# A change to a kernel

A Trainium2 kernel in raw Bass. Each change is traced through the code before it is run; then its result is given, and at the end why.

## The inputs

From the reference program:

~~~python
D_MODEL = 1024
BATCH = 1
SEQ = 1024
DEPTH = 1
HEAD_DIM = 64
N_HEADS = 4
BRANCH_W = N_HEADS * HEAD_DIM
N_BRANCH = 4
Q_BLOCK = 128
CMP_BLOCK = 32
SEL_BLOCK = 64
SEL_TOPK = 16
NSA_WINDOW = 512
SWA_WINDOW = 128
SWA_KV_HEADS = 2
RET_CHUNK = 128
RMS_EPS = 1e-6
LN_EPS = 1e-5
NEG_INF = -1e30
TINY = 1e-30
FORCED_SCORE = 1e4
IN_WIDTHS = (
    BRANCH_W, 6 * HEAD_DIM, 3 * N_HEADS, BRANCH_W,
    BRANCH_W, SWA_KV_HEADS * HEAD_DIM, SWA_KV_HEADS * HEAD_DIM, BRANCH_W,
    BRANCH_W, BRANCH_W, BRANCH_W, BRANCH_W,
    BRANCH_W, BRANCH_W, BRANCH_W, BRANCH_W,
)
IN_W = sum(IN_WIDTHS)
IN_OFFSETS = tuple(int(v) for v in np.cumsum(IN_WIDTHS)[:-1])
D_MIX = D_MODEL
D_CONF = D_MIX // 4
D_ATT = D_MIX // 4
D_SC = D_MIX // 4
D_POOL = D_MIX - D_CONF - D_ATT - D_SC
N_ATT_HEADS = D_ATT // HEAD_DIM
CONF_KERNEL = 31
SC_KERNEL = 3
POOL_WINDOWS = (2, 4, 8, 16)
N_POOL_GROUPS = len(POOL_WINDOWS)
POOL_GROUP_DIM = D_POOL // N_POOL_GROUPS
D_FF = 4 * D_MODEL
def setup_inputs(seed=0):
    out = dict(first_inputs(seed))
    for name, value in second_inputs(seed + 1).items():
        if name != "x":
            out[name + "_2"] = value
    return out
def setup_inputs(seed=0):
    import zlib
    import numpy as np
    out = dict(_drawn_inputs(seed))
    spreads = {}
    factors = {'b_ada': 3.53,
     'norm_g': 3.641,
     'cmp_pos': 8.0,
     'sink': 200.0,
     'b_forget_2': 8.0,
     'conf_ln_g_2': 3.643,
     'conf_ln_b_2': 21.35,
     'pool_scale_2': 2.775,
     'g_ple_pre_2': 5.764}
    for name, (base, spread) in spreads.items():
        noise = np.random.default_rng([zlib.crc32(name.encode()), seed]).standard_normal(out[name].shape)
        drawn = base * np.exp(spread * noise) if base else spread * noise
        out[name] = jnp.asarray(drawn.astype(out[name].dtype))
    for name, factor in factors.items():
        out[name] = (out[name] * factor).astype(out[name].dtype)
    return out
~~~

## The kernel

This version passes the check below. Parts that the changes do not touch are left out, as marked.

~~~python
from contextlib import ExitStack
import numpy as np
import concourse.bass as bass
from concourse import mybir
ALU = mybir.AluOpType
ACT = mybir.ActivationFunctionType
F32 = mybir.dt.float32
F32R = mybir.dt.float32r
BF16 = mybir.dt.bfloat16
I32 = mybir.dt.int32
AX = mybir.AxisListType.X
P = 128
S = 1024
D = 1024
NC = D // P
NB = S // P
H = 4
DH = 64
BW = H * DH
HALF = 512
# ... lines 21 to 25 left out
QSCALE = DH ** -0.5
# ... lines 27 to 65 left out
BLOCK_OFF = [P * int(v) for v in np.cumsum([0] + BLOCK_LEN)]
# ... lines 67 to 71 left out
def weight(ev):
    if ev[0] == "soft":
        u, first, n = ev[1:]
# ... lines 75 to 82 left out
    for n, ev in enumerate(dense):
# ... lines 84 to 114 left out
    _, half, j = STICK[s]
# ... lines 116 to 133 left out
        ev = dense_part_events([br + "z0", br + "z1"])
# ... lines 135 to 177 left out
    for ev in TIMELINE:
# ... lines 179 to 217 left out
def build(nc, xT, pT, wstream, wada, vecs, tables, rtables, cw1, cw2, wpw, wpool, out):
    with ExitStack() as ctx:
# ... lines 220 to 225 left out
        def sem(name):
            return ctx.enter_context(nc.semaphore(name))
# ... lines 228 to 246 left out
        sbuf = [at("sbuf%d" % i, 145 + 4 * i, [P, S]) for i in range(2)]
        pbuf = [at("pbuf%d" % i, 153 + 4 * i, [P, S]) for i in range(2)]
# ... lines 249 to 258 left out
        brv = at("brv", 177, [P, 2, NB, P])
        dq = at("dq", 64, [P, 2, S])
        dk = at("dk", 72, [P, 2, S])
        dv = at("dv", 80, [P, 2, NB, P])
        dt_ = at("dt", 88, [P, 2, NB, P])
# ... lines 264 to 267 left out
        ada2 = [at("ada20", 129, [P, 8, HALF]), at("ada21", 161, [P, 8, HALF])]
        ada_sum = [at("ada_sum%d" % i, kib, [P, D]) for i, kib in enumerate((186, 190, 153))]
        acc2 = at("acc2", 161, [P, S])
# ... lines 271 to 273 left out
        cacc = at("cacc", 64, [P, 2, S])
# ... lines 275 to 279 left out
        sx = at("sx", 92, [P, S])
# ... lines 281 to 283 left out
        def small(name, shape, dt=F32):
            n = int(np.prod(shape[1:])) * (2 if dt == BF16 else 4)
            t = at(name, small_at[0], shape, dt)
            small_at[0] += (n + 31) // 32 * 32 / 1024
            return t
        vec = small("vec", [P, NVEC])
        identb = small("identb", [P, P], BF16)
        upb = small("upb", [P, P], BF16)
        lowb = small("lowb", [P, P], BF16)
        csil = small("csil", [P, 8])
        mod = small("mod", [P, 24])
        gmul = small("gmul", [P, 8])
        nsink = small("nsink", [P, 4])
        fgp = small("fgp", [P, 8])
        nmx = small("nmx", [P, 4])
        den = small("den", [P, 4])
        esk = small("esk", [P, 4])
        fac = small("fac", [P, 4])
        token = small("token", [P, 2])
# ... lines 303 to 308 stand in the diff
        assert base + small_at[0] * 1024 <= 229344, small_at[0]
        cw2s = at("cw2s", 185, [DH, CMP_W2])
        wpws = at("wpws", 186, [P, 2, BW])
        wpls = at("wpls", 188, [P, 2, P])
        def t_(name, a=0, n=None):
            o, w = TABLES[name]
            return tab[:, o + a:o + (w if n is None else a + n)]
# ... lines 316 to 319 left out
        ps4 = psum("ps4", [P, S])
        ps6 = psum("ps6", [P, HALF])
        ps7 = psum("ps7", [P, HALF])
        psb = [ps4[:, 0:HALF], ps4[:, HALF:S]]
        skz = [psb[0], psb[1], ps6]
        res_dram = nc.dram_tensor("res_dram", [P, NC, S], F32, kind="Internal").ap()
        small_in, x_in, raw_in, rtab_in = (sem(n) for n in ("small_in", "x_in", "raw_in", "rtab_in"))
        ada_in = [[sem("ada_in%d%d" % (i, half)) for half in range(2)] for i in range(3)]
        cmp_in, xres_in, res_out, res_in, p_in, pw_in, out_done = (
            sem(n) for n in ("cmp_in", "xres_in", "res_out", "res_in", "p_in", "pw_in", "out_done"))
        x_lo2, pq_done, pq_used, tq_done, tq_added, n2_t, res_odd, turned = (
            sem(n) for n in ("x_lo2", "pq_done", "pq_used", "tq_done", "tq_added", "n2_t", "res_odd", "turned"))
        w_hi, w_lo, tile_done = sem("w_hi"), sem("w_lo"), sem("tile_done")
        slot_free = [sem("slot_free0"), sem("slot_free1")]
        x_hi, x_lo, x_src = sem("x_hi"), sem("x_lo"), sem("x_src")
        y_src, y_hi, y_lo = sem("y_src"), sem("y_hi"), sem("y_lo")
        u_src, u_hi, u_lo = sem("u_src"), sem("u_hi"), sem("u_lo")
        prod_done, sum_done = sem("prod_done"), sem("sum_done")
        csil_done, mod_mm, mod_done, masks_done = sem("csil_done"), sem("mod_mm"), sem("mod_done"), sem("masks_done")
        chunk_ready, sq_done, sq_added, nsum, nstd, nrstd = (
            sem(n) for n in ("chunk_ready", "sq_done", "sq_added", "nsum", "nstd", "nrstd"))
        dve_chain, act_chain, pool_chain = sem("dve_chain"), sem("act_chain"), sem("pool_chain")
        s_scores, s_biased, s_negmax, s_exp, s_pt, s_ptsb, s_out, s_norm, s_esk = (
            sem(n) for n in ("s_scores", "s_biased", "s_negmax", "s_exp", "s_pt", "s_ptsb", "s_out", "s_norm", "s_esk"))
        r_s, r_st, r_qx, r_state, r_o, r_y, r_sq, r_var, ret_done = (
            sem(n) for n in ("r_s", "r_st", "r_qx", "r_state", "r_o", "r_y", "r_sq", "r_var", "ret_done"))
        k_z, k_abs, k_log, k_sp, k_sum, k_r, k_a, k_mask, k_o, k_y = (
            sem(n) for n in ("k_z", "k_abs", "k_log", "k_sp", "k_sum", "k_r", "k_a", "k_mask", "k_o", "k_y"))
        c_pos, c_h, c_hs, c_kv, c_kvs, c_s, c_sb, c_e, c_p, c_t, c_tb, c_o, c_y = (
            sem("c_%s" % n) for n in ("pos", "h", "hs", "kv", "kvs", "s", "sb", "e", "p", "t", "tb", "o", "y"))
        f_x, f_abs, f_log, f_c, f_ct, f_ci, f_bc, f_cb = (
            sem("f_%s" % n) for n in ("x", "abs", "log", "c", "ct", "ci", "bc", "cb"))
        conf_done, m_mean, m_cent, m_sq, m_var, m_std, m_hat, m_silu, m_pw, m_pool, m_pool_in, sc_done, pl_in, pl_done = (
            sem(n) for n in ("conf_done", "m_mean", "m_cent", "m_sq", "m_var", "m_std", "m_hat", "m_silu", "m_pw",
                             "m_pool", "m_pool_in", "sc_done", "pl_in", "pl_done"))
# ... lines 355 to 360 stand in the diff
        def wait_evacuated(eng, name, extra=0):
            g = TILE[name] + extra
            eng.wait_ge(slot_free[g % 2], g // 2 + 1)
# ... lines 364 to 384 left out
        mix_sources = [(4, scy[:, 0, :]), (5, scy[:, 1, :]), (2, pbuf[0][:]), (3, pbuf[1][:]),
                       (6, ply[:, 0, :]), (7, ply[:, 1, :]), (0, cu[:, 0, :]), (1, cu[:, 1, :])]
        def query_ids(u, first, count):
            ids = [QID[v] for v in ((u, u + 1) if u == first else (u + 1,)) if v < first + count and v in QFIRST]
# ... lines 389 to 394 left out
        def _(sp):
# ... lines 396 to 404 left out
            def load_weights(b):
# ... lines 406 to 408 left out
                src = wstream[BLOCK_OFF[b]:BLOCK_OFF[b] + P * n].rearrange("(p n) -> p n", p=P)
                sp.dma_start(raw[:, 0:n], src).then_inc(raw_in, 16)
            load_weights(0)
            sp.dma_start(rtab[:], rtables).then_inc(rtab_in, 16)
            for half in range(2):
                sp.dma_start(ada2[half][:], wada[2][:, :, half * HALF:(half + 1) * HALF]).then_inc(ada_in[2][half], 16)
            for ev in TIMELINE:
# ... lines 416 to 425 left out
                elif ev[0] == "norm2":
                    for n in range(NC):
                        sp.wait_ge(chunk_ready, n + 1)
                        sp.dma_start(res_dram[:, n, :], mm[:, n, :]).then_inc(res_out, 16)
                elif ev[0] == "mix":
                    sp.wait_ge(pl_done, 2)
# ... lines 432 to 449 left out
        def _(pe):
            mm_ = nc.tensor.matmul
# ... lines 452 to 466 left out
            def dense(b, part):
# ... lines 468 to 493 left out
                else:
# ... lines 495 to 502 left out
                    for j, (w, x) in enumerate(((w_h, uhi), (w_h, ulo), (w_l, uhi))):
                        for half in range(2):
                            o = mm_(slot[(g + t) % 2][:, half * HALF:(half + 1) * HALF], w[:, kc, t, :],
                                    x[:, kc, half * HALF:(half + 1) * HALF],
# ... lines 507 to 509 left out
            def turn(name):
# ... lines 511 to 515 left out
                for tb in range(NB):
                    o = nc.tensor.transpose(slot[g % 2][:, tb * rows:(tb + 1) * rows], z[0:rows, tb * P:(tb + 1) * P],
                                            t_("ident")[0:rows, 0:rows])
                o.then_inc(tile_done, 1)
            def ytrans(g, n):
                wait_slot(g)
                for tb in range(NB):
# ... lines 523 to 545 stand in the diff
                        wait_evacuated(pe, "turned Dt1")
                        wait_evacuated(pe, "Dk1")
                        wait_evacuated(pe, "Dk0")
                        pe.wait_ge(mod_done, 2)
                    if n >= 2:
                        pe.wait_ge(r_st, n - 1)
                    for h in (0, 2, 1, 3):
# ... lines 553 to 555 left out
                        o = mm_(psb[n % 2][:, h * P:(h + 1) * P], dk[r0:r0 + DH, h // 2, n * P:(n + 1) * P],
                                dq[r0:r0 + DH, h // 2, n * P:(n + 1) * P], start=True, stop=True)
                    if n >= 1:
                        pe.wait_ge(r_state, min(n, NB - 1))
                    if n < NB - 1:
                        for h in range(H):
                            r0 = DH * (h % 2)
                            o = mm_(ps6[r0:r0 + DH, (h // 2) * DH:(h // 2 + 1) * DH],
# ... lines 564 to 566 left out
                if n >= 1:
# ... lines 568 to 574 left out
                    for h in (0, 2, 1, 3):
# ... lines 576 to 578 left out
                        oo = ps7[:, h * DH:(h + 1) * DH]
                        o = mm_(oo, sbuf[m % 2][:, h * P:(h + 1) * P], dv[:, h // 2, m, r0:r0 + DH],
                                start=True, stop=m == 0)
                        if m >= 1:
                            o = mm_(oo, pbuf[m % 2][r0:r0 + DH, (h // 2) * P:(h // 2 + 1) * P],
                                    rst[r0:r0 + DH, m, h // 2, :], start=False, stop=True)
                    o.then_inc(r_o, 1)
            def transposes(m, bi):
# ... lines 587 to 590 left out
                for c in range(4 * bi, min(nb, 4 * bi + 4)):
                    o = nc.tensor.transpose(ps6[:, (c - 4 * bi) * P:(c - 4 * bi + 1) * P],
                                            sring[m % 3][:, c * P:(c + 1) * P], t_("ident"))
                o.then_inc(s_pt, 1)
            def soft(u, first, count):
# ... lines 596 to 618 left out
                if u < first + count:
# ... lines 620 to 639 left out
                    for c0 in range(0, w, HALF):
# ... lines 641 to 646 left out
                        if ph == "FGT" and c1 == w:
                            o = mm_(ps4[:, w - P:w], identb[:], upb[:], start=False, stop=True,
                                    skip_group_check=True)
# ... lines 650 to 653 left out
            def stick(s):
# ... lines 655 to 668 left out
                if 2 <= s < NSTICK + 2:
# ... lines 670 to 672 left out
                    first = j == 4 * half + 3
                    pe.wait_ge(k_sp, m + 1)
                    o = mm_(skz[m % 3][:, c0:HALF], t_("tri"), skt[m % 4][:, c0:HALF], start=False, stop=first,
                            skip_group_check=True)
# ... lines 677 to 681 left out
                if s >= 3:
# ... lines 683 to 689 left out
                    for i in range(c0 // P, 4):
                        qb = 4 * half + i
                        o = mm_(ps7[:, qb * DH:(qb + 1) * DH], ska[m % 2][:, i * P:(i + 1) * P],
                                brv[:, h // 2, j, DH * (h % 2):DH * (h % 2) + DH],
                                start=(half == 0 and j == 3 and i == 3), stop=(half == 1 and j == 0 and i == 3),
                                skip_group_check=True)
# ... lines 696 to 755 left out
            def modulation(t):
                pe.wait_ge(ada_acc, {1: 1, 0: 2, 2: 3}[t])
                for n in range(NC):
                    o = mm_(ps6[:, 8 * t + n:8 * t + n + 1], ada_sum[t][:, n * P:(n + 1) * P], t_("ones", 0, 1),
# ... lines 760 to 764 left out
            for ev in TIMELINE:
# ... lines 766 to 772 left out
                elif ev[0] == "ytrans":
                    if ev[2] == 0:
                        if ev[1] == "D":
# ... lines 776 to 785 left out
                elif ev[0] == "soft":
                    if ev[2] == U_FGT and ev[1] < U_FGT + NFGT and unit(ev[1])[2] == 0:
# ... lines 788 to 792 left out
                        for half in range(2):
                            o = mm_(psb[half], t_("ident")[0:4, h:h + 1].to_broadcast([4, P]), ct[0:4, half * HALF:(half + 1) * HALF],
# ... lines 795 to 797 left out
                    soft(ev[1], ev[2], ev[3])
                elif ev[0] == "stick":
                    stick(ev[1])
                elif ev[0] == "cmp":
# ... lines 802 to 818 stand in the diff
                        ytrans(TILE["yE%d" % n], n)
                    pe.wait_ge(pw_in, 32)
                    pe.wait_ge(pl_done, 2)
                    for t in range(2):
                        if t:
                            pe.wait_ge(m_pool_in, 1)
                        for half in range(2):
                            o = mm_(psb[half], wpls[:, t, :], ply[:, t, half * HALF:(half + 1) * HALF],
# ... lines 827 to 829 left out
                    for t in range(2):
                        pe.wait_ge(conf_done, 2)
                        for half in range(2):
                            o = mm_(psb[half], t_("ones"), cacc[:, t, half * HALF:(half + 1) * HALF],
                                    start=t == 0, stop=t == 1)
# ... lines 835 to 844 stand in the diff
                            pe.wait_ge(m_pw_in, 1)
                        for t in range(2):
                            for half in range(2):
                                o = mm_(psb[half], wpws[:, t, n * P:(n + 1) * P],
                                        cacc[:, t, half * HALF:(half + 1) * HALF], start=t == 0, stop=t == 1)
                        o.then_inc(m_pw, 1)
        @block.scalar
        def _(act):
# ... lines 853 to 858 left out
            def split_wide(k, src):
                nc.scalar.activation(xhi[:, k, :], src, ACT.Copy).then_inc(x_hi, 1)
            def square(k, j, n, src):
                if n == 0:
                    act.wait_ge(nsum, k)
                if n >= 3:
                    act.wait_ge(sq_added, 7 * j + n - 2)
                dst = pbuf[0] if n == 0 else sbuf[n % 2]
                nc.scalar.activation(dst[:], src, ACT.Square).then_inc(sq_done, 1)
            def chunk_square(j, n, src):
                if n < 2 and j:
                    act.wait_ge(nsum, (0, 4, 5, 6)[j])
                if n >= 2:
# ... lines 872 to 881 stand in the diff
                if name[0] in "DBCAE" and name[1] in "qk" and name[2:] in ("0", "1"):
                    wait_tile(act, g)
                    t = int(name[2])
                    q = name[1] == "q"
                    dst = ((dq if q else dk) if name[0] == "D" else (brq if q else brk))[:, t, :]
                    nc.scalar.activation(dst, slot[g % 2][:], ACT.Copy,
                                         scale=QSCALE if q else 1.0).then_inc(slot_free[g % 2], 1)
# ... lines 889 to 933 left out
                elif name[0] == "o":
# ... lines 935 to 937 left out
                    if n >= 3:
                        act.wait_ge(tq_added, n - 2)
                    nc.scalar.activation((acc2 if n == 0 else sqr2[n % 2])[:], mm[:, n, :], ACT.Square,
                                         scale=v_("final_g", n, 1)).then_inc(tq_done, 1)
                elif name == "Ef":
# ... lines 943 to 946 left out
                    nc.scalar.activation(cb[0:4, :], cb[0:4, :], ACT.Exp, scale=-1.0).then_inc(act_chain, 1)
                    act.wait_ge(act_chain, NSTICK + 1)
                    nc.scalar.activation(cb[0:4, :], cb[0:4, :], ACT.Ln, bias=1.0).then_inc(f_log, 1)
# ... lines 950 to 999 left out
            def soft(u, first, count):
# ... lines 1001 to 1010 left out
                if u < first + count:
                    ph, h, i, lo, nb = unit(u)
                    act.wait_ge(s_negmax, u + 1)
                    if ph == "SWA":
                        nc.scalar.activation(esk[:, u % 4:u % 4 + 1], v_("sink", h, 1), ACT.Exp,
                                             bias=nmx[:, u % 4:u % 4 + 1]).then_inc(s_esk, 1)
                    w = nb * P
                    nc.scalar.activation(sring[u % 3][:, 0:w], sring[u % 3][:, 0:w], ACT.Exp,
                                         bias=nmx[:, u % 4:u % 4 + 1],
                                         accum_out=den[:, u % 4:u % 4 + 1]).then_inc(s_exp, 1)
            def stick(s):
                if 2 <= s < NSTICK + 2:
# ... lines 1023 to 1027 left out
                    nc.scalar.activation(ska[m % 2][:, c0:HALF], skz[m % 3][:, c0:HALF], ACT.Exp).then_inc(k_a, 1)
                if s < NSTICK:
# ... lines 1030 to 1032 left out
                    nc.scalar.activation(t, t, ACT.Exp, scale=-1.0).then_inc(act_chain, 1)
                    act.wait_ge(act_chain, s + 1)
                    nc.scalar.activation(t, t, ACT.Ln, bias=1.0).then_inc(k_log, 1)
# ... lines 1036 to 1041 left out
            for ev in TIMELINE:
# ... lines 1043 to 1054 left out
                elif ev[0] == "retnorm":
                    act.wait_ge(r_var, 1)
                    nc.scalar.activation(st32[:, 2, :], st32[:, 1, :], ACT.Sqrt, bias=t_("eps5"),
                                         scale=1.0 / DH).then_inc(r_sq, 1)
                elif ev[0] == "soft":
                    if ev[2] == U_FGT and ev[1] < U_FGT + NFGT and unit(ev[1])[2] == 0:
                        h = unit(ev[1])[1]
                        act.wait_ge(f_bc, h + 1)
                        nc.scalar.activation(cb[:], ps4[:], ACT.Copy).then_inc(f_cb, 1)
# ... lines 1064 to 1085 left out
                elif ev[0] == "cmp":
                    if ev[1] == 1:
                        act.wait_ge(c_h, 1)
                        nc.scalar.activation(hsil[:, 0:NCMP], psb[0][0:DH, 0:NCMP], ACT.Silu).then_inc(c_hs, 1)
                        nc.scalar.activation(hsil[:, NCMP:].rearrange("p (a c) -> p a c", a=4),
                                             psb[1][0:DH, 0:NCMP].unsqueeze(1).to_broadcast([DH, 4, NCMP]), ACT.Silu
# ... lines 1092 to 1094 left out
                        nc.scalar.activation(vc4[:], ps7[:, 0:DH], ACT.Copy).then_inc(c_kvs, 1)
                    elif ev[1] == 2:
                        act.wait_ge(c_sb, 1)
                        nc.scalar.activation(sbuf[0][:], sbuf[0][:], ACT.Exp).then_inc(c_e, 1)
                    elif ev[1] == 3:
                        for half in range(2):
                            act.wait_ge(c_t, half + 1)
                            nc.scalar.activation(pbuf[1][:, half * HALF:(half + 1) * HALF], ps6[:], ACT.Copy
                                                 ).then_inc(c_tb, 1)
                elif ev[0] == "fprep":
                    act.wait_ge(f_ct, 1)
                    nc.scalar.activation(flat(ci), ps7[:, 0:4 * NB], ACT.Copy).then_inc(f_ci, 1)
                elif ev[0] == "norm1":
                    std(0)
                    act.wait_ge(mod_mm, 1)
                    for n in range(NC):
                        act.wait_ge(x_src, n + 1)
                        split_wide(n, mm[:, n, :])
                elif ev[0] == "split_merged":
                    wait_tile(act, LAST_USE[1])
                    for n in range(NC):
                        act.wait_ge(sum_done, 16 + n + 1)
                        split_wide(n, mm[:, n, :])
# ... lines 1118 to 1125 stand in the diff
                        split_wide(n, res[:, n, :])
                elif ev[0] in ("norm3", "norm4"):
                    k = 3 if ev[0] == "norm3" else 5
                    if k == 5:
# ... lines 1130 to 1139 left out
                    for n in range(NC):
                        act.wait_ge(x_src, 16 + 8 * (k == 5) + n + 1)
# ... lines 1142 to 1148 left out
                elif ev[0] == "mix":
# ... lines 1150 to 1153 left out
                    for t in range(2):
                        act.wait_ge(mix_src, 1 + t)
                        split_wide(2 + t, pbuf[t][:])
                    for t in range(2):
                        act.wait_ge(mix_src, 3 + t)
                        split_wide(6 + t, ply[:, t, :])
                    for t in range(2):
# ... lines 1161 to 1168 stand in the diff
                                             scale=v_("ln_g", t, 1)).then_inc(m_silu, 1)
                    for t in range(2):
                        act.wait_ge(mix_src, 5 + t)
                        split_wide(t, cu[:, t, :])
        @block.gpsimd
        def _(pool):
# ... lines 1175 to 1180 left out
            def split_wide(v, pos, k, src):
                if pos % 2:
                    pool.wait_ge(x_hi, 8 * v + pos + 1)
                    tt(xlo[:, k, :], src, xhi[:, k, :].bitcast(F32), ALU.subtract).then_inc(x_lo, 1)
            def add_square(j, n):
                if n:
# ... lines 1187 to 1189 left out
                    tt(pbuf[0][:], pbuf[0][:], sbuf[n % 2][:], ALU.add).then_inc(sq_added, 1)
            def split_narrow(n, src):
                pool.wait_ge(y_hi, n + 1)
                tt(ylo[:, n % 2, :], src, yhi[:, n % 2, :].bitcast(F32), ALU.subtract).then_inc(y_lo, 1)
# ... lines 1194 to 1200 left out
            def link(ins):
                chain[0] += 1
                ins.then_inc(pool_chain, 1)
                pool.wait_ge(pool_chain, chain[0])
            def window_sums(t):
                v = (sx, su)[t]
# ... lines 1207 to 1210 left out
                else:
                    pool.wait_ge(pl_done, 1)
                src = v
                for step in range(1 + 2 * t + 1):
                    last = step == 2 * t + 1
                    sh = 1 << step
                    dst = zs[step % 2]
# ... lines 1218 to 1223 left out
                    src = dst
            split_weights(0)
            for ev in TIMELINE:
                if ev[0] == "dense":
# ... lines 1228 to 1230 left out
                    if last_part(ev):
# ... lines 1232 to 1235 left out
                        elif name[0] == "o":
                            n = int(name[1])
                            add_square(0, n)
                            if n:
                                pool.wait_ge(tq_done, n + 1)
                                if n > 1:
                                    pool.wait_ge(tq_added, n - 1)
                                tt(acc2[:], acc2[:], sqr2[n % 2][:], ALU.add).then_inc(tq_added, 1)
# ... lines 1244 to 1263 left out
                elif ev[0] == "ret" and 1 <= ev[1] < NB:
                    n = ev[1]
                    if n == 1:
# ... lines 1267 to 1269 left out
                        pool.wait_ge(napplied, 1)
# ... lines 1271 to 1274 left out
                elif ev[0] == "stick":
# ... lines 1276 to 1283 left out
                    if 0 <= m < NSTICK:
# ... lines 1285 to 1298 left out
                        tt(skl[(m + 1) % 2][:, c0:HALF], skl[m % 2][:, c0:HALF], skt[m % 4][:, c0:HALF],
                           ALU.add).then_inc(k_sum, 1)
                elif ev[0] in ("norm1", "split_merged"):
                    for n in range(NC):
                        split_wide(int(ev[0] != "norm1"), n, n, mm[:, n, :])
# ... lines 1304 to 1316 left out
                elif ev[0] == "mix":
                    for pos, (k, src) in enumerate(mix_sources):
                        split_wide(3, pos, k, src)
        @block.vector
        def _(dve):
            v = nc.vector
            chain = [0]
            def link(ins):
                chain[0] += 1
                ins.then_inc(dve_chain, 1)
# ... lines 1327 to 1335 stand in the diff
                if j == 0:
                    dve.wait_ge(res_in, 16 * NC)
                for n in range(NC):
# ... lines 1339 to 1342 left out
            def applied(k, s_, n):
                dve.wait_ge(s_, n)
                if k:
                    dve.wait_ge(napplied, k)
                v.tensor_copy(token[:, 0:1], token[:, 1:2]).then_inc(napplied, 1)
            def copy_out(name, dst, extra=0):
                g = TILE[name] + extra
                wait_tile(dve, g)
                v.tensor_copy(dst, slot[g % 2][:]).then_inc(slot_free[g % 2], 1)
            def evacuate(b):
                kind, name = BLOCKS[b]
                g = TILE[name]
                if name[0] in "DBCA" and name[1] == "m":
# ... lines 1356 to 1358 left out
                    dst = mm[:, n, :] if r == 0 else zs[0][:]
                    v.tensor_tensor(dst, slot[(g + 1) % 2][:], zs[0][:], ALU.mult
# ... lines 1361 to 1367 left out
                elif name == "Ef":
# ... lines 1369 to 1371 left out
                    link(v.memset(pbuf[1][0:4, :], 1.0))
                    dve.wait_ge(f_log, 1)
                    link(v.scalar_tensor_tensor(out=pbuf[0][0:4, :], in0=ct[0:4, :], scalar=0.0, in1=cb[0:4, :],
                                                op0=ALU.min, op1=ALU.subtract))
                    v.tensor_tensor_scan(ct[0:4, :], pbuf[1][0:4, :], pbuf[0][0:4, :], 0.0, ALU.mult, ALU.add
# ... lines 1377 to 1403 left out
                elif name in ("Ep0", "Ep1"):
# ... lines 1405 to 1407 left out
                    for r0, z in ((0, zs[0]), (DH, zs[1])):
# ... lines 1409 to 1414 left out
                        if r0:
                            ins.then_inc(pl_done, 1)
# ... lines 1417 to 1445 left out
            def turn(name):
                g, t = TILE["turned " + name], int(name[2])
                wait_tile(dve, g)
                if name[1] == "v":
                    dst = (dv if name[0] == "D" else brv)[:, t, :, :].rearrange("p b n -> p (b n)")
# ... lines 1451 to 1458 left out
            def split_wide(v_, pos, k, src):
                if pos % 2 == 0:
                    dve.wait_ge(x_hi, 8 * v_ + pos + 1)
                    v.tensor_tensor(xlo[:, k, :], src, xhi[:, k, :].bitcast(F32), ALU.subtract).then_inc(x_lo2, 1)
            def soft(u, first, count):
# ... lines 1464 to 1480 left out
                def factor(step):
# ... lines 1482 to 1491 left out
                    elif step == (2 if ph == "SWA" else 1):
                        v.reciprocal(f, d).then_inc(s_fac, 1)
# ... lines 1494 to 1496 left out
                if u < first + count:
# ... lines 1498 to 1506 left out
                    else:
                        o = (NB - 1 - ui + ulo_) * P
                        v.scalar_tensor_tensor(out=sring[u % 3][:, 0:w], in0=t_("dist", o, w), scalar=SLOPES[uh],
                                               in1=ps4[:, 0:w], op0=ALU.mult, op1=ALU.add).then_inc(s_biased, 1)
# ... lines 1511 to 1521 left out
            def stick(s):
# ... lines 1523 to 1541 left out
                if s >= 3 and STICK[s - 3][1:] == (1, 0):
# ... lines 1543 to 1546 left out
                    v.tensor_copy(ytok[:, :, h * DH:(h + 1) * DH],
                                  ps7[:].rearrange("p (b d) -> p b d", b=NB)).then_inc(k_y, 1)
            def retention(n):
                if n < NB:
# ... lines 1551 to 1555 left out
                    v.tensor_tensor(sbuf[n % 2][:, 0:HALF], psb[n % 2], dtab, ALU.mult).then_inc(r_st, 1)
# ... lines 1557 to 1571 left out
                if n >= 1:
                    m = n - 1
                    dve.wait_ge(r_o, m + 1)
                    v.tensor_copy(ytok[:, m, :], ps7[:, 0:BW]).then_inc(r_y, 1)
            def retention_norm():
# ... lines 1577 to 1580 left out
                dve.wait_ge(r_y, NB)
# ... lines 1582 to 1623 left out
            link(v.tensor_copy(identb[:], t_("ident")))
# ... lines 1625 to 1628 left out
            def ada_products(t, tiles):
                for kc, parts in enumerate(tiles):
                    for cols, src, loaded in parts:
                        dve.wait_ge(ada_in[t][loaded], 16)
                        dst = ada_sum[t][:, cols]
# ... lines 1634 to 1650 left out
            for ev in TIMELINE:
# ... lines 1652 to 1662 left out
                elif ev[0] == "gate_mod":
                    ada_products(2, [[(slice(half * HALF, (half + 1) * HALF), ada2[half][:, kc, :], half)
# ... lines 1665 to 1683 left out
                elif ev[0] == "conv":
# ... lines 1685 to 1687 left out
                    if k == 0:
                        wait_evacuated(dve, "Eca%d" % t)
                        link(v.tensor_scalar(cacc[:, t, :], cu[:, t, :], v_("dw", 31 * t + 30, 1), None, ALU.mult))
                    if k < 30:
                        ins = v.scalar_tensor_tensor(out=cacc[:, t, sh:S], in0=cu[:, t, 0:S - sh], scalar=w,
                                                     in1=cacc[:, t, sh:S], op0=ALU.mult, op1=ALU.add)
# ... lines 1694 to 1696 left out
                            ins.then_inc(conf_done, 1)
                elif ev[0] == "norm1":
                    rstd(0)
                    dve.wait_ge(mod_done, 1)
# ... lines 1701 to 1707 stand in the diff
                            split_wide(0, n - 1, n - 1, mm[:, n - 1, :])
                    applied(0, x_src, 8)
                elif ev[0] == "split_merged":
# ... lines 1711 to 1733 stand in the diff
                    post, pre = ("g_mix_post", "g_mlp_pre") if k == 3 else ("g_mlp_post", "g_ple_pre")
                    add_residual(k, (k - 3) // 2, post)
                    applied(k, t_ready, 8 * (k - 1) // 2)
                    rstd(k + 1)
                    for n in range(NC + 1):
                        if n < NC:
                            wait_residual(dve, (k - 3) // 2, n)
                            scaled(mm[:, n, :], res[:, n, :], v_(pre, n, 1), x_src)
                        if n:
                            split_wide(4 if k == 3 else 5, n - 1, n - 1, mm[:, n - 1, :])
                    applied(k + 1, x_src, 24 + 4 * (k - 3))
                elif ev[0] == "norm5":
                    add_residual(7, 2, "g_ple_post")
                elif ev[0] == "mix":
                    split_wide(3, 0, 4, scy[:, 0, :])
                    dve.wait_ge(s_norm, 128)
                    for t in range(2):
                        g = TILE["yE%d" % t]
                        wait_tile(dve, g)
                        v.tensor_copy(pbuf[t][:], slot[g % 2][:]).then_inc(slot_free[g % 2], 1)
                        wait_evacuated(dve, "yE%d" % t)
                        v.tensor_copy(token[:, 0:1], token[:, 1:2]).then_inc(mix_src, 1)
                    split_wide(3, 2, 2, pbuf[0][:])
                    for t in range(2):
                        dve.wait_ge(m_pool, t + 1)
                        v.tensor_scalar(ply[:, t, :], ps4[:], v_("pool_scale", t, 1), None, ALU.mult
                                        ).then_inc(m_pool_in, 1)
                        dve.wait_ge(m_pool_in, t + 1)
                        v.tensor_copy(token[:, 0:1], token[:, 1:2]).then_inc(mix_src, 1)
                    split_wide(3, 4, 6, ply[:, 0, :])
                    dve.wait_ge(m_mean, 1)
                    for t in range(2):
# ... lines 1766 to 1774 stand in the diff
                        dve.wait_ge(m_pw_in, t + 1)
                        v.tensor_copy(token[:, 0:1], token[:, 1:2]).then_inc(mix_src, 1)
                    split_wide(3, 6, 0, cu[:, 0, :])
def tables():
# ... lines 1779 to 1787 left out
    put("ident", p == c)
# ... lines 1789 to 1791 left out
    put("ones", 1.0)
    put("up", np.where(c > p, NEG, 0.0))
    put("low", np.where(c > p, 0.0, NEG))
    i = np.arange(NB * NCMP)[None, :]
# ... lines 1796 to 1801 left out
    put("eps6", 1e-6)
# ... lines 1803 to 1814 left out
def pack_weights(inp):
    w1, w2 = inp["w_in"][0], inp["w_in_2"][0]
    wm, wb, wo = inp["w_merge"][0], inp["w_br"][0], inp["w_out"][0]
    bi = {"A": 0, "B": 1, "C": 2, "D": 3}
# ... lines 1819 to 1836 left out
        elif name in ("Bk0", "Bk1"):
# ... lines 1838 to 1847 left out
        elif name[0] in "ox":
# ... lines 1849 to 1920 left out
~~~

## The check

Each version is built for the chip and then run in the instruction-level simulator with its race detector on. The run must end, and the outputs must be finite and agree with the reference within bounds. A version can fail by a data race, a semaphore race, a deadlock, NaN or inf, wrong values, a read of memory that it has not written, or a refusal by the build. The simulator fills memory that was never written with NaN and refuses most reads of bytes that still belong to an earlier tile. The race detector takes semaphore waits and drains, with what follows from them, as order. Queue order serves between TensorE's matmuls and transposes, except in the row-tile case below; on another engine it does not order a compute instruction's write after an earlier compute instruction's read, whatever the distance. It also counts as data races, when nothing orders them, two engines on one PSUM bank and 32-partition quadrant, reads included; two matmuls from different row tiles of one tiling mode into one bank and quadrant; and two Pool instructions in which different Q7 cores both read or both write the same 16 partitions, the cores being counted from each operand's start partition. A wait on an engine's compute instruction covers its earlier compute instructions. Most reads of SBUF or PSUM bytes last written under another tensor's name are refused, padding included.

## Change 1, to the kernel above

~~~diff
--- before.py
+++ after.py
@@ -303,6 +303,8 @@
         gates = small("gates", [P, NB, 12])
         st32 = small("st32", [P, 4, 32])
         ci = small("ci", [P, NB, 4])
+        rms = small("rms", [P, 2, NB])
+        rrms = small("rrms", [P, 2, NB])
         kct = small("kct", [P, NCMP])
         vc4 = small("vc4", [P, DH])
         hsil = small("hsil", [DH, 5 * NCMP])
@@ -355,6 +357,7 @@
         pe_order = sem("pe_order")
         kh_done, kl_done, qh_done, ql_done, ada_acc, s_fac = (
             sem(n) for n in ("kh_done", "kl_done", "qh_done", "ql_done", "ada_acc", "s_fac"))
+        nrow, m_rstd, m_row = sem("nrow"), sem("m_rstd"), sem("m_row")
         res_added, t_ready, napplied, mix_src, m_pw_in = (
             sem(n) for n in ("res_added", "t_ready", "napplied", "mix_src", "m_pw_in"))
         nblocks = len(BLOCKS)
@@ -523,23 +526,34 @@
                     o = nc.tensor.transpose(slot[g % 2][:, tb * P:(tb + 1) * P], ytok[:, tb, n * P:(n + 1) * P],
                                             t_("ident"))
                 o.then_inc(tile_done, 1)
-            def column_sum(k, acc, added, n):
+            def square_sums(place, src, first, last):
+                for tb in range(NB):
+                    o = mm_(ps7[:, place * NB + tb:place * NB + tb + 1], src[:, tb * P:(tb + 1) * P],
+                            t_("ones", 0, 1), start=first and tb == 0, stop=last and tb == NB - 1,
+                            skip_group_check=True)
+                return o
+            def column_sum(k, acc, added, n, place=0):
                 pe.wait_ge(added, n)
-                pe.wait_ge(nstd, k)
-                for half in range(2):
-                    o = mm_(psb[half], t_("ones"), acc[:, half * HALF:(half + 1) * HALF], start=True, stop=True)
-                o.then_inc(nsum, 1)
+                if place == 0:
+                    pe.wait_ge(nstd, k)
+                square_sums(place, acc, place == 0, True).then_inc(nsum, 1)
             def chunk_sums(k, j):
                 if k:
                     pe.wait_ge(nstd, k)
                 for n in range(NC):
                     pe.wait_ge(pq_done, 8 * j + n + 1)
-                    for half in range(2):
-                        o = mm_(psb[half], t_("ones"), sbuf[n % 2][:, half * HALF:(half + 1) * HALF],
-                                start=n == 0, stop=n == 7)
+                    o = square_sums(0, sbuf[n % 2], n == 0, n == NC - 1)
                     if n < 7:
                         o.then_inc(pq_used, 1)
                 o.then_inc(nsum, 1)
+            def broadcast(k, place=0):
+                pe.wait_ge(nrstd, k + 1)
+                if k:
+                    pe.wait_ge(napplied, k)
+                for tb in range(NB):
+                    o = mm_(ps4[:, tb * P:(tb + 1) * P], rrms[:, place, tb:tb + 1].to_broadcast([P, P]),
+                            t_("ident"), start=True, stop=True)
+                o.then_inc(nrow, 1)
             def retention(n):
                 if n < NB:
                     if n == 0:
@@ -802,17 +816,26 @@
                     compress(ev[1])
                 elif ev[0] == "fprep":
                     forget_prep(ev[1])
+                elif ev[0] == "norm1":
+                    broadcast(0)
                 elif ev[0] == "norm2":
                     column_sum(1, pbuf[0], sq_added, 7)
-                    column_sum(2, acc2, tq_added, 7)
+                    column_sum(2, acc2, tq_added, 7, 1)
+                    broadcast(1, 1)
+                    broadcast(2)
                 elif ev[0] == "norm3":
                     column_sum(3, pbuf[0], sq_added, 14)
+                    broadcast(3)
                     chunk_sums(4, 1)
+                    broadcast(4)
                 elif ev[0] == "norm4":
                     chunk_sums(5, 2)
+                    broadcast(5)
                     chunk_sums(6, 3)
+                    broadcast(6)
                 elif ev[0] == "norm5":
                     column_sum(7, pbuf[0], sq_added, 21)
+                    broadcast(7)
                 elif ev[0] == "mix":
                     pe.wait_ge(s_norm, 128)
                     for n in range(2):
@@ -835,10 +858,13 @@
                     o.then_inc(m_mean, 1)
                     pe.wait_ge(m_sq, 2)
                     for t in range(2):
-                        for half in range(2):
-                            o = mm_(psb[half], t_("ones"), sbuf[t][:, half * HALF:(half + 1) * HALF],
-                                    start=t == 0, stop=t == 1)
+                        o = square_sums(0, sbuf[t], t == 0, t == 1)
                     o.then_inc(m_var, 1)
+                    pe.wait_ge(m_rstd, 1)
+                    for tb in range(NB):
+                        o = mm_(ps4[:, tb * P:(tb + 1) * P], rrms[:, 0, tb:tb + 1].to_broadcast([P, P]),
+                                t_("ident"), start=True, stop=True)
+                    o.then_inc(m_row, 1)
                     pe.wait_ge(m_silu, 2)
                     for n in range(2):
                         if n:
@@ -872,10 +898,11 @@
                     act.wait_ge(pq_used, 7 * j + n - 1)
                 nc.scalar.activation(sbuf[n % 2][:], src, ACT.Square).then_inc(pq_done, 1)
             def std(k):
-                act.wait_ge(nsum, k + 1)
+                act.wait_ge(nsum, 3 if k == 1 else k + 1)
                 if k:
-                    act.wait_ge(napplied, k)
-                nc.scalar.activation(pbuf[1][:], ps4[:], ACT.Sqrt, bias=t_("eps6"), scale=1.0 / D).then_inc(nstd, 1)
+                    act.wait_ge(nrstd, k)
+                nc.scalar.activation(rms[:, 0, :], ps7[:, 0:NB], ACT.Sqrt, bias=t_("eps6"), scale=1.0 / D
+                                     ).then_inc(nstd, 1)
             def evacuate(b):
                 kind, name = BLOCKS[b]
                 g = TILE[name]
@@ -1118,8 +1145,8 @@
                 elif ev[0] == "norm2":
                     std(1)
                     act.wait_ge(n2_t, 1)
-                    nc.scalar.activation(pbuf[0][:], pbuf[0][:], ACT.Sqrt, bias=t_("eps6"),
-                                         scale=1.0 / D).then_inc(nstd, 1)
+                    nc.scalar.activation(rms[:, 1, :], rms[:, 1, :], ACT.Sqrt, bias=t_("eps6"), scale=1.0 / D
+                                         ).then_inc(nstd, 1)
                     wait_tile(act, LAST_USE[2])
                     for n in range(NC):
                         act.wait_ge(x_src, 8 + n + 1)
@@ -1161,8 +1188,8 @@
                         act.wait_ge(m_cent, t + 1)
                         nc.scalar.activation(sbuf[t][:], cacc[:, t, :], ACT.Square).then_inc(m_sq, 1)
                     act.wait_ge(m_var, 1)
-                    act.wait_ge(pl_done, 2)
-                    nc.scalar.activation(sx[:], ps4[:], ACT.Sqrt, bias=t_("eps6"), scale=1.0 / BW).then_inc(m_std, 1)
+                    nc.scalar.activation(rms[:, 0, :], ps7[:, 0:NB], ACT.Sqrt, bias=t_("eps6"), scale=1.0 / BW
+                                         ).then_inc(m_std, 1)
                     for t in range(2):
                         act.wait_ge(m_hat, t + 1)
                         nc.scalar.activation(cacc[:, t, :], cacc[:, t, :], ACT.Silu, bias=v_("ln_b", t, 1),
@@ -1327,9 +1354,10 @@
                 dve.wait_ge(dve_chain, chain[0])
             def rstd(k):
                 dve.wait_ge(nstd, k + 1)
-                link(v.reciprocal(pbuf[1][:], pbuf[1][:]))
+                v.reciprocal(rrms[:, 0, :], rms[:, 0, :]).then_inc(nrstd, 1)
+                dve.wait_ge(nrow, k + 1)
             def scaled(dst, src, g, s_):
-                v.scalar_tensor_tensor(out=dst, in0=src, scalar=g, in1=pbuf[1][:], op0=ALU.mult, op1=ALU.mult
+                v.scalar_tensor_tensor(out=dst, in0=src, scalar=g, in1=ps4[:], op0=ALU.mult, op1=ALU.mult
                                        ).then_inc(s_, 1)
             def add_residual(k, j, post):
                 rstd(k)
@@ -1701,7 +1729,7 @@
                     for n in range(NC + 1):
                         if n < NC:
                             link(v.scalar_tensor_tensor(out=mm[:, n, :], in0=mm[:, n, :], scalar=gmul[:, n:n + 1],
-                                                        in1=pbuf[1][:], op0=ALU.mult, op1=ALU.mult))
+                                                        in1=ps4[:], op0=ALU.mult, op1=ALU.mult))
                             v.tensor_scalar(mm[:, n, :], mm[:, n, :], mod[:, n:n + 1], None, ALU.add
                                             ).then_inc(x_src, 1)
                         if n:
@@ -1711,23 +1739,26 @@
                     for n in range(NC):
                         split_wide(1, n, n, mm[:, n, :])
                 elif ev[0] == "norm2":
-                    rstd(1)
+                    dve.wait_ge(nstd, 2)
+                    link(v.reciprocal(rrms[:, 0, :], rms[:, 0, :]))
                     dve.wait_ge(nsum, 3)
-                    link(v.tensor_tensor(pbuf[0][:], ps4[:], pbuf[1][:], ALU.mult))
-                    v.tensor_tensor(pbuf[0][:], pbuf[0][:], pbuf[1][:], ALU.mult).then_inc(n2_t, 1)
+                    link(v.tensor_tensor(rms[:, 1, :], ps7[:, NB:2 * NB], rrms[:, 0, :], ALU.mult))
+                    v.tensor_tensor(rms[:, 1, :], rms[:, 1, :], rrms[:, 0, :], ALU.mult).then_inc(n2_t, 1)
                     dve.wait_ge(nstd, 3)
-                    link(v.reciprocal(pbuf[0][:], pbuf[0][:]))
-                    link(v.tensor_tensor(pbuf[0][:], pbuf[0][:], pbuf[1][:], ALU.mult))
+                    link(v.reciprocal(rrms[:, 1, :], rms[:, 1, :]))
+                    v.tensor_tensor(rrms[:, 1, :], rrms[:, 1, :], rrms[:, 0, :], ALU.mult).then_inc(nrstd, 2)
+                    dve.wait_ge(nrow, 2)
                     for n in range(NC + 1):
                         if n < NC:
                             v.scalar_tensor_tensor(out=res[:, n, :], in0=mm[:, n, :], scalar=fgp[:, n:n + 1],
-                                                   in1=pbuf[0][:], op0=ALU.mult, op1=ALU.mult).then_inc(x_src, 1)
+                                                   in1=ps4[:], op0=ALU.mult, op1=ALU.mult).then_inc(x_src, 1)
                         if n:
                             split_wide(2, n - 1, n - 1, res[:, n - 1, :])
+                    applied(1, x_src, 16)
+                    dve.wait_ge(nrow, 3)
                     for n in range(NC):
                         scaled(mm[:, n, :], mm[:, n, :], v_("final_g", n, 1), chunk_ready)
-                    applied(1, chunk_ready, 8)
-                    applied(2, x_src, 16)
+                    applied(2, chunk_ready, 8)
                     dve.wait_ge(res_out, 16 * NC)
                 elif ev[0] in ("norm3", "norm4"):
                     k = 3 if ev[0] == "norm3" else 5
@@ -1766,9 +1797,10 @@
                         v.scalar_tensor_tensor(out=cacc[:, t, :], in0=ps4[:], scalar=-1.0 / BW, in1=cacc[:, t, :],
                                                op0=ALU.mult, op1=ALU.add).then_inc(m_cent, 1)
                     dve.wait_ge(m_std, 1)
-                    link(v.reciprocal(sx[:], sx[:]))
+                    v.reciprocal(rrms[:, 0, :], rms[:, 0, :]).then_inc(m_rstd, 1)
+                    dve.wait_ge(m_row, 1)
                     for t in range(2):
-                        v.tensor_tensor(cacc[:, t, :], cacc[:, t, :], sx[:], ALU.mult).then_inc(m_hat, 1)
+                        v.tensor_tensor(cacc[:, t, :], cacc[:, t, :], ps4[:], ALU.mult).then_inc(m_hat, 1)
                     for t in range(2):
                         dve.wait_ge(m_pw, t + 1)
                         v.tensor_copy(cu[:, t, :], ps4[:]).then_inc(m_pw_in, 1)
~~~

### Trace

1. The hunks in order.
 - Small tiles `rms`, `rrms`, each `[P, 2, NB]` F32, 64 bytes per partition.
 - Semaphores `nrow`, `m_rstd`, `m_row`.
 - PE: `square_sums` writes `[P,1]` columns of `ps7`; `column_sum` and `chunk_sums` use it instead of `psb`; `broadcast` writes `ps4` from `rrms` and `t_("ident")`.
 - PE events: `norm1` to `norm5` call `broadcast`; mix puts the variance in `ps7` and the row in `ps4`.
 - ACT: `std`, the second norm2 sqrt and the mix sqrt read `ps7` or `rms`; waits become nsum 3 for k == 1 and `nrstd`; the mix `pl_done` wait goes.
 - DVE: `rstd`, `scaled`, norm1, norm2 and mix use `rrms` and `ps4`; `applied(1)` moves.

2. Space and names. Growth is 128 bytes; the total rests on left-out lines, so no sum can be formed. `rms[:, 0]` is first written by `std(0)`, `rrms[:, 0]` by `rstd(0)`, `rms[:, 1]` and `rrms[:, 1]` in norm2, all before their reads.

3. Arithmetic of `square_sums`. Stationary `src[:, tb*P:(tb+1)*P]` is [128,128] and moving is a [128,1] column of ones, so the output has 128 tokens in partitions and one column. Column tb, partition p holds token 128·tb+p. `broadcast`: stationary `rrms[:, place, tb:tb+1].to_broadcast([P, P])` has value r[k] in row k; times the identity gives out[m,n] = r[n]. Every partition gets the row, as the old sum over ones gave. The kernel already takes a broadcast stationary operand in the FGT code.

4. Do the single start flags keep the sums right? The Trainium skill's PSUM page says that a first matmul clears the bits of the whole 2 KiB bank on the quadrants written, and later ones overwrite where the bit is clear. `chunk_sums`: n=0, tb=0 starts and clears; tb=1..7 overwrite; n=1..7 add, as start is false. In norm2, place 0 starts at column 0; place 1 has `first` false, and columns 8..15 are clear, so they overwrite. No start follows between columns of one sum. In mix t=0 starts and t=1 adds. Right sums. In `broadcast` each start clears bits only, and no column is accumulated afterwards.

5. norm1 run. PE sums to `ps7`, nsum 1 (the call is left out). ACT `std(0)` waits nsum 1, gives nstd 1. DVE reciprocal gives nrstd 1, then waits nrow 1. PE `broadcast(0)` waits nrstd 1 and gives nrow 1. DVE then reads `ps4` with `mm` from SBUF, one PSUM tensor input only. Before PE reuses `ps4`, the dense work needs the split of chunk 7, which hangs on x_src 8, after the eighth read.

6. norm2 sums. `column_sum(1)` waits sq_added 7 and nstd 1, gives nsum 2. `column_sum(2, acc2, tq_added, 7, 1)` has no nstd wait and writes `ps7` at once. Could ACT read that bank meanwhile? `act.wait_ge(nsum, 3 if k == 1 else k + 1)` holds ACT until both sums end. DVE reads `ps7[:, NB:2 * NB]` only after nstd 2 and nsum 3, so after ACT's read. The bank is used by one engine at a time.

7. norm2 small chain. `rrms[:, 0]` = r1, linked; `rms[:, 1]` = sum·r1, linked; times r1 gives n2_t. ACT takes the root in place, nstd 3. DVE inverts into `rrms[:, 1]`, linked, and multiplies by r1 with `then_inc(nrstd, 2)`: nrstd goes 1 to 3. The formula is the old one per token. The Trainium skill names an increment of 1 for compute semaphores; whether 2 is refused is not shown by any printed line, and this stays a small risk. If it is applied as written, the counts are right.

8. norm2 broadcasts. `broadcast(1, 1)` waits nrstd 2 and napplied 1, gives nrow 2. DVE reads `ps4` eight times for `res`, x_src reaches 16, and `applied(1, x_src, 16)` makes napplied 2. `broadcast(2)` waits nrstd 3, napplied 2: the overwrite of `ps4` follows every read. It sends `rrms[:, 0]` = r1, which `final_g` scaling needs. DVE waits nrow 3, writes `mm` in place; the earlier reads of `mm` are covered by x_src 16. `applied(2, chunk_ready, 8)` makes napplied 3. SP's wait on chunk_ready n+1 is only later, never unmet.

9. Is `ps7` free when norm2 starts? Its earlier readers are DVE and ACT in the branches. sq_added 7 needs Pool to add squares of `o` tiles, made from `mm` that DVE merged in queue after the branch reads, whose ytok copies precede the y transposes. ACT's `vc4` read precedes data those branches consume. Some waits are left out, but the printed dependence goes through later instructions of the same engines.

10. Mix. PE waits s_norm 128, so softmax is done with `ps7`. m_sq 2 comes after both m_cent reads of `ps4`. ACT waits m_var, writes `rms[:, 0]`; its old reader was DVE's norm2 reciprocal, before n2_t, which ACT had awaited. DVE gives m_rstd, PE writes `ps4`, m_row 1, DVE reads twice for m_hat, ACT gives m_silu 2, and only then does PE write `psb` for m_pw. The removed `pl_done` wait guarded `sx`, which is no longer touched here; PE waits pl_done 2 before m_var anyway.

11. Reuse of `rms` and `rrms` afterwards. `std(3)` waits nrstd 3, which does not cover the mix reciprocal. ACT waited m_hat 2, later on DVE's queue than that reciprocal, so the read is covered. `rrms[:, 0]` is rewritten in `rstd(3)` after m_row and nrow 3, so both PE reads are over.

12. norm3: nstd 3 → nsum 4 → nstd 4 → nrstd 4 → nrow 4. ACT squares the residual, PE `chunk_sums(4)` waits nstd 4, so `std(3)` has read `ps7`; nsum 5, nstd 5. `applied(3)` gave napplied 4, DVE gives nrstd 5, `broadcast(4)` waits nrstd 5 and napplied 4, nrow 5. No cycle. norm4 repeats with 5 and 6; norm5 `broadcast(7)` waits nrstd 8 and napplied 7, met by `applied(6)`. The chunk_square thresholds 4, 5, 6 still match nsum.

13. Weighing. No race, cycle or wrong sum was found. The riskiest new access is the two-part `ps7` sum in norm2 beside ACT's read, closed by `act.wait_ge(nsum, 3 if k == 1 else k + 1)`; next come the increment by 2 and the unseen small-area total. The forecast is that the version passes.

Verdict before the run: it passes the check (chance of passing: 84 in 100).

### Result

The version passed the check.

## Why change 1 passed

A near version failed with a data race:

~~~text
PsumBankConflict: PSUM bank conflict (core 0): Activation READ(ps7) and the earlier PE WRITE(ps7) both use PSUM bank 7, partitions 0-31, and nothing orders them: the earlier instruction is PE instruction #5798 and engine Activation is only synchronized with PE instructions through #5790.
Prior Instruction I-7671 :  PE Matmult out=[dt.float32@ps7_set+15:[[512, 128], [1, 1]]] in=[dt.float32@tab_116_set+1536:[[2470, 128], [1, 1]], dt.float32@acc2_103_set+896:[[1024, 128], [1, 128]]] start_tensor_calc=False stop_tensor_calc=True tile_size=(128, 128) tile_position=(0, 0)  update:S[nsum]++1
[cut]
~~~

From that version to this one:

~~~diff
--- before.py
+++ after.py
@@ -899,5 +899,5 @@
                 nc.scalar.activation(sbuf[n % 2][:], src, ACT.Square).then_inc(pq_done, 1)
             def std(k):
-                act.wait_ge(nsum, k + 1)
+                act.wait_ge(nsum, 3 if k == 1 else k + 1)
                 if k:
                     act.wait_ge(nrstd, k)
~~~

The weakest place is norm2, where both column sums now land in `ps7`. `column_sum(2, acc2, tq_added, 7, 1)` skips `pe.wait_ge(nstd, k)` because its place is 1, so the PE may write columns 8 to 15 straight after columns 0 to 7. ACT's `std(1)` reads `ps7[:, 0:NB]`. The columns are disjoint, but the bank and quadrants are the same, and the Trainium skill's PSUM page states that any two engines there collide whatever the address. The checker's stated rule says the same.

The line that keeps it right is `act.wait_ge(nsum, 3 if k == 1 else k + 1)`: norm1 gives nsum 1, the two norm2 sums give 2 and 3, so ACT reads after both.

The near version waited for only nsum 2. Its message names the pair: ACT READ(ps7) against PE #5798, output `ps7_set+15`, input `acc2` at +896. That is place 1, tb 7, the last matmul of the second sum. ACT was synchronized only through #5790, eight matmuls earlier, likely the end of the first sum.

In the kernel before the change, `pe.wait_ge(nstd, k)` held the second sum until ACT had read the first. DVE reads `ps7[:, NB:2 * NB]` after nstd 2 and nsum 3, so it meets neither engine there.

The trace in hindsight. The forecast was right. Step 6 decided it: it asked whether ACT could read the bank during the second sum and closed this with the very line in which the near version differs. The recounted semaphore values agree: nsum 3, nrstd 3 and napplied 3 after norm2; norm5 needs nrstd 8 and napplied 7, and both are met. Step 2's open space total and step 7's doubt over `then_inc(nrstd, 2)` are settled for the build and simulator only; the chip is not run. Step 9 rested partly on left-out waits, and step 5 on left-out dense waits and the left-out norm1 sum.

To carry over. When two sums move into disjoint columns of one PSUM bank and the second no longer waits for the reader of the first, check that the reader's wait count covers both sums, because the hazard goes by bank and quadrant, not by column.
